# A change to a kernel

A Trainium2 kernel in raw Bass. Each change is traced through the code before it is run; then its result is given, and at the end why.

## The inputs

From the reference program:

~~~python
D_MODEL = 1024
BATCH = 1
SEQ = 1024
DEPTH = 2
DEC_BATCH = 8
DEC_SEQ = 16
PAST_LEN = 256
CHUNK = 64
N_MIXERS = 2
N_S5_LAYERS = (DEPTH + 1) // 2
N_MLSTM_LAYERS = DEPTH // 2
S5_GROUP_CH = 16
S5_GROUPS = D_MODEL // S5_GROUP_CH
S5_STATE = 64
MLSTM_PROJ = 2
MLSTM_INNER = MLSTM_PROJ * D_MODEL
MLSTM_HEADS = 4
MLSTM_HEAD_DIM = MLSTM_INNER // MLSTM_HEADS
MLSTM_CONV = 4
QKV_BLOCK = 4
N_QKV_BLOCKS = MLSTM_INNER // QKV_BLOCK
D_FF = 2816
FFN_CONV = 3
NORM_EPS = 1e-6
LN_EPS = 1e-5
F_BIAS_LO = 3.0
F_BIAS_HI = 6.0
kernel_name = "s5_mlstm_interleaved_streaming_step"
~~~

The reference program's inputs, by name, type and shape:

~~~text
x_prompt: float32 [1, 1024, 1024]
x_sample: float32 [8, 16, 1024]
state_s5_re: float32 [1, 8, 64, 64]
state_s5_im: float32 [1, 8, 64, 64]
state_mlstm_C: float32 [1, 8, 4, 512, 512]
state_mlstm_n: float32 [1, 8, 4, 512]
state_mlstm_m: float32 [1, 8, 4]
state_mlstm_conv: float32 [1, 8, 3, 2048]
state_ffn_conv: float32 [2, 8, 2, 5632]
norm_g: float32 [2, 4, 1024]
s5_A_re: float32 [1, 64, 64]
s5_A_im: float32 [1, 64, 64]
s5_log_dt: float32 [1, 64]
s5_B_re: float32 [1, 64, 64, 16]
s5_B_im: float32 [1, 64, 64, 16]
s5_C_re: float32 [1, 64, 16, 64]
s5_C_im: float32 [1, 64, 16, 64]
s5_D: float32 [1, 1024]
s5_w_glu: float32 [1, 1024, 2048]
mlstm_w_up: float32 [1, 1024, 4096]
mlstm_conv_w: float32 [1, 4, 2048]
mlstm_conv_b: float32 [1, 2048]
mlstm_wq: float32 [1, 512, 4, 4]
mlstm_wk: float32 [1, 512, 4, 4]
mlstm_wv: float32 [1, 512, 4, 4]
mlstm_w_gate: float32 [1, 6144, 8]
mlstm_b_gate: float32 [1, 8]
mlstm_norm_g: float32 [1, 2048]
mlstm_skip: float32 [1, 2048]
mlstm_w_down: float32 [1, 2048, 1024]
ffn_w_up: float32 [2, 1024, 5632]
ffn_conv_w: float32 [2, 3, 5632]
ffn_conv_b: float32 [2, 5632]
ffn_w_down: float32 [2, 2816, 1024]
~~~

## The kernel

This version passes the check below. Parts that the changes do not touch are left out, as marked.

~~~python
from collections import namedtuple
from contextlib import ExitStack
import numpy as np
import concourse.bass as bass
from concourse import mybir
F32 = mybir.dt.float32
F32R = mybir.dt.float32r
I32 = mybir.dt.int32
ALU = mybir.AluOpType
ACT = mybir.ActivationFunctionType
AX = mybir.AxisListType
P = 128
D = 1024
KD = D // P
SEQ, STREAMS, STEPS = 1024, 8, 16
T = SEQ + STREAMS * STEPS
NB = 3
# ... lines 18 to 22 left out
SC = STREAMS * STEPS // L
SH = STEPS // L
PAIRS = GROUPS // 2
BATCH = 8
# ... lines 27 to 30 left out
INNER, HEADS, DH = 2048, 4, 512
IT = INNER // P
HT = DH // P
# ... lines 34 to 40 left out
class Env:
    def __init__(self, nc, outer):
        self.nc, self.outer, self.scope = nc, outer, outer
        self.count, self.held = 0, []
# ... lines 45 to 47 left out
    def at(self, name, shape, where, dt=F32):
        self.count += 1
        return self.nc.alloc_sbuf_tensor_at(f"{name}_{self.count}", list(shape), dt, offset=where)
    def sem(self, name):
        self.count += 1
        handle = self.nc.alloc_semaphore(name=f"{name}_{self.count}")
        self.held.append(handle)
        return handle
# ... lines 56 to 62 left out
class Link:
    def __init__(self, eng, sem):
        self.eng, self.sem, self.n = eng, sem, 0
# ... lines 66 to 71 left out
    env.ident = env.sb("ident", [P, P])
    env.ones = env.sb("ones", [P, P])
    env.cst = env.sb("cst", [P, 4])
# ... lines 75 to 87 left out
    env.eps, env.ln_eps, env.half_pi = env.cst[:, 0:1], env.cst[:, 1:2], env.cst[:, 2:3]
class Chain:
    def __init__(self, eng, sem):
        self.eng, self.sem, self.n = eng, sem, 0
    def mark(self, ins):
        self.n += 1
# ... lines 94 to 100 stand in the diff
SLOTS = SH + 1 + SJ + 1
CW = PC + SC
def s5(env, i, x_dram, h_head, h_rest, outs):
    nc, bank = env.nc, env.bank
    H4, NBAT = 4, PAIRS // 4
    HALVES = 2 * NBAT
    us_d, z_d = env.dram("us_d", [P, D]), env.dram("z_d", [NBAT, P, 8, CW])
    def at(name, shape, where, dt=F32):
        env.count += 1
        return nc.alloc_sbuf_tensor_at(f"{name}_{env.count}", list(shape), dt, offset=where)
    spot, places = S5_BASE, {}
# ... lines 112 to 124 left out
    toep = [at(f"toep{k}", [P, 8, P], pl[w]) for k, w in enumerate(("toep0", "toep1", "ct"))]
# ... lines 126 to 131 left out
    prod = [at(f"prod{k}", [P, 2048], pl[w]) for k, w in enumerate(("t0", "t1", "bar0", "wt0"))]
# ... lines 133 to 136 left out
    wt = [at(f"wt{k}", [P, 2, BATCH, P], w) for k, w in enumerate((pl["wt0"], pl["z0"], pl["z0"] + 8192, pl["bar0"]))]
# ... lines 138 to 151 left out
    last, fin_s = at("last", [P, 2, STREAMS, PAIRS], pl["brow"]), at("fin_s", [P, 2, 2, P], pl["brow"] + 2048)
    fin_p = at("fin_p", [PAIRS, 2, P], pl["w"])
    sem = env.sem
# ... lines 155 to 187 left out
    with nc.Block() as block:
# ... lines 189 to 228 left out
        def _(pool):
            for k, b in enumerate((i["s5_B_re"], i["s5_B_im"])):
# ... lines 231 to 246 left out
            for k in range(4):
                row = slice(32 * k, 32 * k + SC)
                pool.tensor_copy(us[row, :, :, :], us_raw[row, :, :].rearrange("p j (g c) -> p g j c", c=CH)).then_inc(us_laid, 1)
# ... lines 250 to 265 left out
            def rest(b):
                pool.wait_ge(headed, 3 * b + 3)
                for dst, head, tokens in zip(spread_of(h_rest, b), spread_of(h_head, b), tokens_of(b)):
                    m = pool.tensor_tensor(dst, tokens, head.bitcast(F32), ALU.subtract)
# ... lines 270 to 406 left out
        def _(act):
            for k, c in enumerate((i["s5_C_re"], i["s5_C_im"])):
                act.dma_start(crow[:, k, :, :], c[0].rearrange("g c n -> (g c) n").rearrange("(q r) n -> r q n", r=P)).then_inc(c_in, 16)
            for k, h in enumerate((i["state_s5_re"], i["state_s5_im"])):
# ... lines 411 to 449 left out
            for p in range(PAIRS):
                act.wait_ge(summed, p + 1)
                sums = bank[4 + p % 4][:, 0:2 * CW].rearrange("n (r c) -> n r c", r=2)
                act.activation(st[:, :, 0:SH, p, :], sums[:, :, 0:SC].rearrange("n r (h s) -> n r h s", s=STREAMS), ACT.Copy)
                act.activation(st[:, :, SH + 2:, p, :], sums[:, :, SC:].rearrange("n r (j g) -> n r j g", g=SG), ACT.Copy).then_inc(left, 1)
# ... lines 455 to 476 left out
            def heads(b):
                act.wait_ge(z_moved[b % 2], 80 * (b // 2 + 1) + (48 if b == NBAT - 1 else 0))
                act.wait_ge(z_moved_pool[b % 2], 48 * (b // 2 + 1 - (b == NBAT - 1)))
                for dst, tokens in zip(spread_of(h_head, b), tokens_of(b)):
                    act.activation(dst, tokens, ACT.Copy).then_inc(headed, 1)
# ... lines 482 to 497 left out
        def _(dve):
# ... lines 499 to 579 left out
            for n in range(PAIRS // BATCH):
                ps, dst = slice(BATCH * n, BATCH * n + BATCH), bar[n % 2]
# ... lines 582 to 585 left out
                dve.tensor_copy(dst[:, :, :, L - 1, :], bb[:, :, ps, :]).then_inc(barred, 1)
                t = [x[:, 0:BATCH * (L - 1) * CH].rearrange("p (q j c) -> p q j c", j=L - 1, c=CH) for x in (btmp, otmp)]
                by = [bcast(pwr[:, r, :, ps].rearrange("p j q -> p q j"), 3, CH) for r in range(2)]
                for o in range(2):
                    mark(tt(dst[:, o, :, 0:L - 1, :], bcast(bb[:, o, ps, :], 2, L - 1), by[0], ALU.mult))
                    mark(tt(t[o], bcast(bb[:, 1 - o, ps, :], 2, L - 1), by[1], ALU.mult))
                sync()
                for o in range(2):
                    out = dst[:, o, :, 0:L - 1, :]
# ... lines 595 to 637 left out
            def sweep(ps, n):
                row = lambda k: st[:, :, k, ps, :].rearrange("p r q g -> p r (q g)")
# ... lines 640 to 643 left out
                for j in range(1, SJ):
                    advance(row(SH + 1 + j), row(SH + 2 + j), by, kind)
# ... lines 646 to 671 left out
            def sweep_samples():
                row = lambda c: st[:, :, SH - c, :, :].rearrange("p r q s -> p r (q s)")
                kind = prod[1][:, 0:1024].rearrange("p (k r m) -> p k r m", k=2, r=2)
                by = tab[:, :, :, :, :].rearrange("p k r q g -> p k r (q g)")
                for c in range(SH):
                    advance(row(c), row(c + 1), by, kind)
# ... lines 678 to 682 left out
            for k, size in enumerate(PARTS):
# ... lines 684 to 693 left out
            for b in range(NBAT - 2, NBAT):
                dve.wait_ge(headed, 3 * b + 3)
                for dst, head, tokens in zip(spread_of(h_rest, b), spread_of(h_head, b), tokens_of(b)):
                    dve.tensor_tensor(dst, tokens, head.bitcast(F32), ALU.subtract)
PAIRS_PART = [k for k, size in enumerate(PARTS) for _ in range(size // 4)]
def held(eng, counter):
    eng.sem_inc(counter, 1)
class Weights:
    def __init__(self, env):
        self.raw = [env.sb(f"w_raw{k}", [P, D]) for k in range(2)]
        self.head = [env.sb(f"w_head{k}", [P, D], F32R) for k in range(2)]
        self.rest = [env.sb(f"w_rest{k}", [P, D], F32R) for k in range(2)]
        self.landed = [env.sem(f"w_landed{k}") for k in range(2)]
        self.rounded, self.split, self.used = env.sem("w_rounded"), env.sem("w_split"), env.sem("w_used")
        self.freed = env.sem("w_freed")
    def load(self, sp, n, slot, src, first=False):
# ... lines 710 to 713 left out
    def _arrived(self, eng, n, slot, first):
        eng.wait_ge(self.landed[slot], 8 * n + 16 - 8 * slot)
        if not first:
            eng.wait_ge(self.used, n - 1)
    def round(self, act, n, slot, first=False):
        self._arrived(act, n, slot, first)
        act.activation(self.head[slot][:, :], self.raw[slot][:, :], ACT.Copy).then_inc(self.rounded, 1)
    def subtract(self, dve, n, slot, first=False):
# ... lines 722 to 727 left out
def up_tile(pe, env, n, slot, x_head, x_rest, banks):
# ... lines 729 to 731 left out
        for lhs, rhs, first, last in ((w.head, x_head, k == 0, False), (w.head, x_rest, False, False),
                                      (w.rest, x_head, False, k == KD - 1)):
# ... lines 734 to 736 left out
    m.then_inc(w.used, 1)
# ... lines 738 to 740 left out
        env.scope = scope
# ... lines 742 to 759 left out
    head = taps - 1
    return u[:, 0:head + SEQ], u[:, head + SEQ:width].rearrange("p (s t) -> p s t", s=STREAMS)
class Renewal:
    COUNT = STREAMS * HEADS
# ... lines 764 to 777 stand in the diff
    def unit(self, b, n):
        return b * 3 + (n // 2 - 1)
    def half(self, b, n):
# ... lines 781 to 789 stand in the diff
        return whole.rearrange("(p e t) k -> p e t k", e=2, t=2)[:, n % 2, :, :]
    def inside(self, b, n):
        return not isinstance(b, int) or 0 <= 6 * b + n - 2 < self.HALVES
# ... lines 793 to 799 stand in the diff
        sp.dma_start(self.room[n % 2][:, :, :], self.rows_of(self.old, b, n)).then_inc(self.old_in[n % 2], 16)
    def store(self, sp, b, n):
        sp.wait_ge(self.renewed, self.half(b, n) + 1)
        sp.dma_start(self.rows_of(self.new, b, n), self.room[n % 2][:, :, :]).then_inc(self.stored[n % 2], 16)
    def sync(self, sp, b, p, n):
# ... lines 805 to 808 left out
        if self.inside(b, n - 3):
            self.load(sp, b, n - 3)
    def ended(self, sp):
        for k in range(2):
            sp.wait_ge(self.stored[k], 16 * self.COUNT)
# ... lines 814 to 823 stand in the diff
        by = self.decay[:, u:u + 1] if isinstance(u, int) else self.decay[:, bass.ds(u, 1)]
        dve.wait_ge(self.old_in[n % 2], (u + 1) * 16)
        dve.wait_ge(self.grown, self.half(b, n) + 1)
        dve.scalar_tensor_tensor(out=room[:, :, :], in0=room[:, :, :], scalar=by, in1=self.sums[:, :].rearrange("p (t k) -> p t k", t=2),
                                 op0=ALU.mult, op1=ALU.add).then_inc(self.renewed, 1)
# ... lines 829 to 835 left out
FRONT_ROOM = S5_BASE + 69344
class Norm:
    def __init__(self, env, f, x_dram, post, pre, h_head, h_rest, x, sq, wide, small, gathers=0):
        self.env, self.f, self.x_dram, self.post, self.pre = env, f, x_dram, post, pre
        self.h_head, self.h_rest, self.x, self.sq, self.wide = h_head, h_rest, x, sq, wide
        self.root, self.inv = small[0:2], small[2:4]
        sem = env.sem
        self.x_in, self.stored, self.split, self.renewed = ([sem(f"{n}{c}") for c in range(NB)] for n in ("x_in", "stored", "split", "renewed"))
        self.squared, self.summed, self.rooted, self.inverted = (sem(n) for n in ("squared", "summed", "rooted", "inverted"))
        self.widened, self.spread_, self.used = (sem(n) for n in ("widened", "spread", "used"))
        self.scaled, self.headed = (sem(n) for n in ("scaled", "headed"))
        self.gathered, self.gathers = sem("gathered"), gathers
# ... lines 848 to 856 left out
    def store(self, eng, c, k):
        eng.wait_ge(self.renewed[c], k + 1)
        eng.dma_start(self.rows_of(c)[:, 2 * k:2 * k + 2, :], self.x[c][:, 2 * k:2 * k + 2, :]).then_inc(self.stored[c], 16)
    def squares(self, act, g, k0, k1, ready=None, at=0):
        c, r = self.place(g)
        for k in range(k0, k1):
# ... lines 863 to 874 left out
            if r == 1:
                act.wait_ge(self.renewed[c], k + 1)
# ... lines 877 to 892 left out
    def sums(self, pe, g):
# ... lines 894 to 919 left out
    def spread(self, pe, g):
        pe.wait_ge(self.widened, g + 1)
        if g:
            pe.wait_ge(self.used, g)
# ... lines 924 to 934 left out
    def renew(self, eng, g, k):
# ... lines 936 to 938 left out
        eng.tensor_tensor(x, x, self.pair(self.f, k, c), ALU.add).then_inc(self.renewed[c], 1)
    def scale(self, dve, g, k0, k1, rests=False, renews=True):
# ... lines 941 to 955 left out
        if k1 == KD:
            dve.wait_ge(self.scaled, KD * g + KD)
            dve.sem_inc(self.used, 1)
# ... lines 959 to 965 left out
class Setup:
    def __init__(self, env, i, par, m_par, gate_w, stack, m_stack, c, g4):
        self.i, self.env, self.par, self.m_par, self.gate_w = i, env, par, m_par, gate_w
        self.stack, self.m_stack, self.c, self.g4 = stack, m_stack, c, g4
        self.stack_in, self.m_in, self.c_in, self.g_in, self.turned, self.done, self.formed = (env.sem(n) for n in (
            "stack_in", "m_in", "c_in", "g_in", "turned", "done", "formed"))
    def stacks(self, sp):
        i, r = self.i, 0
        for src in (i["state_ffn_conv"][0].rearrange("s h m -> (s h) m"), i["ffn_conv_w"][0], i["ffn_conv_b"][0:1, :]):
# ... lines 975 to 978 left out
        for src in (i["state_mlstm_conv"][0].rearrange("s h m -> (s h) m"), i["mlstm_conv_w"][0], i["mlstm_conv_b"][0:1, :],
                    i["mlstm_norm_g"][0:1, :], i["mlstm_skip"][0:1, :]):
            sp.dma_start(self.m_stack[r:r + src.shape[0], :], src).then_inc(self.m_in, 16)
            r += src.shape[0]
    def cells(self, sp):
        for k, wt in enumerate(("mlstm_wq", "mlstm_wk", "mlstm_wv")):
# ... lines 985 to 991 left out
    def tensor(self, pe):
# ... lines 993 to 995 left out
        for b, (t0, n) in enumerate(self.BATCHES):
# ... lines 997 to 1004 left out
    def vector(self, dve):
        bank, rows = self.env.bank, self.stack.shape[0]
        for b, (t0, n) in enumerate(self.BATCHES):
# ... lines 1008 to 1033 left out
class Glu:
    def __init__(self, env, w_glu, x_head, x_rest, f, gate):
        self.env, self.w, self.f, self.gate = env, env.w, f, gate
        self.x_head, self.x_rest = x_head, x_rest
        self.src = w_glu[0].rearrange("(k p) m -> p k m", p=P)
        self.gated, self.free = env.sem("gated"), env.sem("free")
        env.units += 2 * NB * KD
# ... lines 1041 to 1046 left out
    def tensor(self, pe, i):
        for h in range(2):
# ... lines 1049 to 1051 left out
            products(pe, self.pair(i)[h], self.w, h, self.x_head, self.x_rest, i // KD).then_inc(self.w.used, 1)
    def scalar(self, act, i):
        act.wait_ge(self.w.used, 2 * i + 1)
# ... lines 1055 to 1057 left out
    def vector(self, dve, i):
        dve.wait_ge(self.w.used, 2 * i + 2)
# ... lines 1060 to 1063 left out
class Ffn:
    H = FTAPS - 1
    TAP, BIAS = STREAMS * H, STREAMS * H + FTAPS
    def __init__(self, env, w_up, w_down, par, tails, x_head, x_rest, f, u, cv, a_head, a_rest, renewal=None, rooms_free=None):
        self.renewal, self.rooms_free = renewal, rooms_free
        self.env, self.w, self.banks, self.n0 = env, env.w, [env.bank[0:NB], env.bank[NB:2 * NB]], env.units
        self.up_src = w_up.rearrange("(k p) m -> p k m", p=P)
        self.down_src = w_down.rearrange("(t p) m -> p t m", p=P)
        self.par, self.tails, self.x_head, self.x_rest, self.f = par, tails, x_head, x_rest, f
        self.u, self.cv, self.a_head, self.a_rest = u, cv, a_head, a_rest
        self.ready, self.halo, self.evac, self.saved, self.conved = (env.sem(n) for n in ("ready", "halo", "evac", "saved", "conved"))
        self.gelued, self.acted, self.headed, self.rested = (env.sem(n) for n in ("gelued", "acted", "headed", "rested"))
        self.come, self.upped, self.down, self.added, self.tap, self.closing = (env.sem(n) for n in (
            "come", "upped", "down", "added", "tap", "closing"))
        self.seq = [halo_views(u[k], FTAPS, UW) for k in range(2)]
        self.last = self.n0 + 6 * FBLOCKS - 2
        env.units = self.last + 2
    def tile_of(self, b, k):
        return b * 2 + (k // 2 + FT * (k % 2))
    def at(self, ap, tile, lo, hi):
        return ap[:, tile, lo:hi] if isinstance(tile, int) else \
            ap[:, bass.ds(tile, 1), lo:hi].rearrange("p o r -> p (o r)")
# ... lines 1086 to 1094 left out
    def sync(self, sp):
        w, renewal = self.w, self.renewal
        def body(b, p_, n):
            start = isinstance(b, int) and b == 0
            for k in range(4):
# ... lines 1100 to 1102 left out
                if renewal and not start:
                    renewal.sync(sp, b, p_, k)
            if renewal and start:
                self.rooms_free(sp)
                for k in range(4):
                    renewal.sync(sp, b, p_, renewal.turn_of(b, k))
            if not start:
                downs(b - 1, 1 - p_, n + 4)
        def downs(b, p_, n, first=4):
            for h in range(2):
                rows = self.down_src[:, 2 * b:2 * b + 2, :] if isinstance(b, int) else self.down_src[:, bass.ds(b * 2, 2), :]
                w.load(sp, n + h, h, rows[:, :, 4 * P * h:4 * P * h + 4 * P])
                if renewal:
                    renewal.sync(sp, b + 1, 1 - p_, first + h)
        self.blocks(sp, body)
        downs(FBLOCKS - 1, (FBLOCKS - 1) % 2, self.last, 0)
        if renewal:
            for n in (2, 3):
                renewal.sync(sp, FBLOCKS, FBLOCKS % 2, n)
            renewal.ended(sp)
# ... lines 1123 to 1137 left out
    def first_up(self, pe, k, c, h_ready):
# ... lines 1139 to 1141 left out
        m.then_inc(self.upped if c < NB - 1 else self.w.used, 1)
    def tensor(self, pe):
        w, banks, renewal = self.w, self.banks, self.renewal
        def body(b, par_, n):
            start = isinstance(b, int) and b == 0
            if renewal and start:
                renewal.tensor(pe, b, par_, 2)
            for k in range(2 if start else 0, 4):
                w.ready(pe, n + k)
                for c in range(NB):
# ... lines 1152 to 1160 left out
                    m.then_inc(self.upped if c < NB - 1 else w.used, 1)
                    if renewal and start and (k, c) in ((2, 0), (3, 0), (3, 2)):
                        renewal.tensor(pe, b, par_, k + 1 + (c == 2))
                if renewal and not start:
                    renewal.tensor(pe, b, par_, k)
            if not isinstance(b, int) or b:
                downs(b - 1, 1 - par_, n + 4, b)
        def downs(b, s, n, ups):
            pe.wait_ge(self.headed, b * 2 + 2)
            pe.wait_ge(self.rested, b * 2 + 2)
            for m in range(KD):
                if m % 4 == 0:
                    w.ready(pe, n + m // 4)
                for c in range(NB):
# ... lines 1175 to 1178 left out
                    self.down_products(pe, banks[m % 2][c], s, c, m).then_inc(w.used if m % 4 == 3 and c == NB - 1 else self.down, 1)
                if renewal and m % 4 == 3:
                    renewal.tensor(pe, ups, 1 - s, 4 + m // 4)
# ... lines 1182 to 1191 left out
    def last_down(self, pe, c, m, ring):
# ... lines 1193 to 1200 left out
        ins.then_inc(self.w.used if c == NB - 1 and m % 4 == 3 else self.closing, 1)
    def last_add(self, dve, c, m, ring):
        j = KD * c + m
        if c == NB - 1 and m % 4 == 3:
            dve.wait_ge(self.w.used, self.last + m // 4 + 1)
# ... lines 1206 to 1209 left out
    def scalar(self, act):
# ... lines 1211 to 1222 left out
        def body(b, p_, n):
            start = isinstance(b, int) and b == 0
            if start:
                for c in range(NB):
                    for k in range(2):
                        if c < NB - 1:
                            act.wait_ge(self.upped, 2 * c + k + 1)
                        else:
                            act.wait_ge(w.used, n + (k + 1))
# ... lines 1232 to 1234 left out
            for k in range(4):
                g, i = k % 2, k // 2
                if not start or k >= 2:
# ... lines 1238 to 1241 left out
                    for c in range(NB):
                        if c < NB - 1:
                            act.wait_ge(self.upped, b * (4 * (NB - 1)) + ((NB - 1) * k + c + 1))
                        else:
                            act.wait_ge(w.used, n + (k + 1))
# ... lines 1247 to 1249 left out
                if g == 1:
# ... lines 1251 to 1253 left out
                    if not isinstance(b, int) or b >= 2:
                        act.wait_ge(w.used, n)
# ... lines 1256 to 1260 left out
    def vector(self, dve):
        H, TAP, w, cv, par, seq, f = self.H, self.TAP, self.w, self.cv, self.par, self.seq, self.f
        dve.wait_ge(self.ready, 2)
        def body(b, p_, n):
            start = isinstance(b, int) and b == 0
            for k in range(4):
# ... lines 1267 to 1283 left out
                if self.renewal:
                    self.renewal.vector(dve, b, self.renewal.turn_of(b, k))
# ... lines 1286 to 1296 left out
        def adds(b, n, m0, m1):
            for m in range(m0, m1):
                for c in range(NB):
                    if m % 4 == 3 and c == NB - 1:
                        dve.wait_ge(w.used, n + (m // 4 + 1))
# ... lines 1302 to 1308 left out
                if m % 4 == 3:
                    w.subtract(dve, n + (2 + m // 4), m // 4)
                    if self.renewal:
                        self.renewal.vector(dve, b + 1, 4 + m // 4)
        self.blocks(dve, body)
class Up:
    def __init__(self, env, w_up, par, tails, gate_w, b_gate, x_head, x_rest, xm_d, xc_d, sz_d, gates, u, xm, xc, sz, gs, bg):
        self.env, self.w, self.banks, self.n0 = env, env.w, [env.bank[0:NB], env.bank[NB:2 * NB]], env.units
        env.units += 2 * IT
        self.src = w_up[0].rearrange("(k p) m -> p k m", p=P)
        self.par, self.tails, self.gate_w, self.b_gate, self.x_head, self.x_rest = par, tails, gate_w, b_gate, x_head, x_rest
        self.xm_d, self.xc_d, self.sz_d, self.gates = xm_d, xc_d, sz_d, gates
        self.u, self.xm, self.xc, self.sz, self.gs, self.bg = u, xm, xc, sz, gs, bg
        self.ready, self.evac, self.filled, self.conved, self.silued, self.zed, self.gated, self.tap, self.all_in, self.bias_in = (
            env.sem(n) for n in ("ready", "evac", "filled", "conved", "silued", "zed", "gated", "tap", "all_in", "bias_in"))
        self.copied = env.sem("copied")
        self.x_out = [env.sem(f"x_out{k}") for k in range(2)]
        self.z_out = [env.sem(f"z_out{k}") for k in range(2)]
        self.up, self.us_ = halo_views(u, MTAPS, UM)
        self.acc = [env.bank[6 + c % 2][32 * c:32 * c + 2 * HEADS, 0:TB] for c in range(NB)]
# ... lines 1329 to 1341 left out
    def sync(self, sp):
        w, past = self.w, self.past
        def store(dst, s, sem, out, j, p_):
            sp.wait_ge(sem, j + 1)
            held(sp, w.freed)
            sp.dma_start(dst[j] if isinstance(j, int) else dst[bass.ds(j, 1)].rearrange("o p t -> (o p) t"),
# ... lines 1348 to 1384 left out
    def first_up(self, pe, h, c, h_ready):
# ... lines 1386 to 1388 left out
        if c == NB - 1:
            m.then_inc(self.w.used, 1)
# ... lines 1391 to 1411 left out
    def scalar(self, act):
        w, past, par, xm, xc, sz, banks = self.w, self.past, self.par, self.xm, self.xc, self.sz, self.banks
        def body(j, p_, n, first, last):
            act.wait_ge(w.used, n + 1)
# ... lines 1416 to 1428 left out
            act.wait_ge(w.used, n + 2)
# ... lines 1430 to 1462 left out
def front(env, i, x_head, x_rest, x_res, m_par, gates, tails, m_tails, xm_d, xc_d, sz_d):
# ... lines 1464 to 1473 left out
    a_head = [env.at(f"a_head{k}", [P, 2, T], a, F32R) for k, a in enumerate((A0, A1))]
    a_rest = [env.at(f"a_rest{k}", [P, 2, T], a + 9216, F32R) for k, a in enumerate((A0, A1))]
# ... lines 1476 to 1491 left out
    xm = [env.at(f"xm{k}", [P, T], a) for k, a in enumerate((A0, A0 + 13824))]
    xc = [env.at(f"xc{k}", [P, T], a) for k, a in enumerate((A0 + 4608, U0 + 4736))]
    sz = [env.at(f"sz{k}", [P, T], a) for k, a in enumerate((A0 + 9216, U0 + 9344))]
# ... lines 1495 to 1498 left out
    with nc.Block() as block:
# ... lines 1500 to 1512 left out
        def _(pool):
# ... lines 1514 to 1532 left out
            pool.wait_ge(w.used, ffn_.last)
# ... lines 1534 to 1555 left out
        def _(pe):
            for k in range(steps):
# ... lines 1558 to 1562 left out
                if c and m in (1, 5):
                    norm1.sums(pe, g + m // 4)
# ... lines 1565 to 1570 left out
            norm1.sums(pe, 4)
# ... lines 1572 to 1575 left out
            norm1.sums(pe, 5)
# ... lines 1577 to 1580 left out
            for c in range(NB):
                for m in range(KD):
                    ffn_.last_down(pe, c, m, 6)
                    if (c, m) == (1, 1):
                        norm2.sums(pe, 0)
                    if (c, m) == (1, 3):
                        norm2.spread(pe, 0)
                    if (c, m) == (2, 0):
                        norm2.sums(pe, 1)
                    if (c, m) == (2, 2):
                        norm2.spread(pe, 1)
                        norm2.sums(pe, 2)
# ... lines 1593 to 1598 left out
            norm2.sums(pe, 3)
            norm2.sums(pe, 4)
# ... lines 1601 to 1605 left out
            norm2.sums(pe, 5)
# ... lines 1607 to 1609 left out
            pe.wait_ge(norm2.used, 6)
            up.tensor(pe)
        @block.scalar
        def _(act):
# ... lines 1614 to 1635 left out
            act.wait_ge(w.used, ffn_.last)
# ... lines 1637 to 1725 left out
class Room:
    HEAD = 3 * DH + 2 * P
    def __init__(self, env):
        self.inputs, self.turns = env.sb("inputs", [P, HEADS * self.HEAD]), env.sb("turns", [P, 2 * T])
        self.joins, self.row = env.sb("joins", [P, 4, DH]), env.sb("row", [P, 2 * (DH + 1)])
        self.sc = [env.sb(f"sc{k}", [P, P]) for k in range(4)]
Stage = namedtuple("Stage", "sync gpsimd tensor scalar vector taken number finished bd_made rows_out")
class PromptCell:
    def __init__(self, env, bd, room, gates):
        self.bd = bd
        two = lambda n, shape: [env.sb(f"{n}{k}", shape) for k in range(2)]
        part = lambda n, size: [room.inputs[:, room.HEAD * h + n:room.HEAD * h + n + size] for h in range(HEADS)]
        self.xc, self.xm, self.sz = ([four(a) for a in part(DH * n, DH)] for n in range(3))
        self.row = part(3 * DH, 2 * P)
        self.q, self.kw = ([four(room.turns[:, DH * (2 * n + k):DH * (2 * n + k) + DH]) for k in range(2)] for n in range(2))
        self.t1, self.qa = ([four(room.joins[:, 2 * n + k, :]) for k in range(2)] for n in range(2))
        self.v = [room.row[:, (DH + 1) * k:(DH + 1) * k + DH + 1] for k in range(2)]
        self.e, self.em, self.sc = room.sc[0:2], room.sc[2:4], two("p_sc", [P, P])
        self.h = [four(gates[:, DH * k:DH * k + DH]) for k in range(2)]
        self.stats, self.mv, self.small = two("p_stats", [P, 6]), two("p_mv", [P, 2]), two("p_small", [P, 4])
# ... lines 1746 to 1762 left out
def mlstm_prompt(env, cell, streams, par, rows_d, cols, tri, xm_d, xc_d, sz_d, hs, space, c_out, n_out):
# ... lines 1764 to 1766 left out
    with ExitStack() as scope:
        env.scope = scope
# ... lines 1769 to 1778 left out
        turn = bank[0]
# ... lines 1780 to 1800 left out
        def ge(eng, sem, c, h, times=1, plus=0):
# ... lines 1802 to 1809 left out
        with nc.Block() as block:
            @block.sync
            def _(sp):
                streams.sync(sp)
                def body(c, h):
# ... lines 1815 to 1817 left out
                    for dst, src in ((cell.xc, xc_d), (cell.xm, xm_d), (cell.sz, sz_d)):
                        sp.dma_start(dst[h][:, :, :], src.rearrange("k p t -> p k t")[:, HT * h:HT * h + HT, cut(c)]).then_inc(x_in[h], 16)
                    src = rows_d[h, c] if isinstance(c, int) else rows_d[h, bass.ds(c, 1)].rearrange("o k t -> (o k) t")
                    sp.dma_start(cell.row[h][:, :], src.rearrange("k t -> (k t)").partition_broadcast(P)).then_inc(x_in[h], 16)
# ... lines 1822 to 1883 left out
            def _(act):
                def keys(c, h):
# ... lines 1886 to 1893 left out
                    act.activation(cell.v[y][:, 0:DH], bank[2][:, :], ACT.Copy).then_inc(vcopied, 1)
# ... lines 1895 to 1898 left out
                def body(c, h):
# ... lines 1900 to 1902 left out
                    act.activation(flat(cell.h[y]), wide(5 * h)[:, 0:DH], ACT.Copy, scale=cell.small[y][:, 1:2]).then_inc(rowed, 1)
# ... lines 1904 to 1908 left out
            def _(pool):
# ... lines 1910 to 1913 left out
                def early():
                    for y in range(2):
                        pool.memset(cell.v[y][:, DH:W], 1.0).then_inc(ready, 1)
# ... lines 1917 to 1933 left out
            def _(dve):
# ... lines 1935 to 1937 left out
                def exponents(c, h):
# ... lines 1939 to 1942 left out
                    dve.tensor_scalar(cell.e[y][:, :], cell.row[h][:, 0:P], col(c, 0, h), 0.0, ALU.add, ALU.min).then_inc(exp_in, 1)
# ... lines 1944 to 1959 left out
                def body(c, h):
# ... lines 1961 to 1963 left out
                    dve.tensor_scalar(m[:, 0:1], num[:, DH:W], col(c, 1, h), None, ALU.max).then_inc(bounded, 1)
# ... lines 1965 to 2000 left out
        with ExitStack() as inner:
# ... lines 2002 to 2019 left out
            def store(eng, p):
                for n in range(p, BLOCKS, 2):
                    eng.wait_ge(kept_c[p], n // 2 + 1)
                    eng.dma_start(c_out[0, 0, n // HT, P * (n % HT):P * (n % HT) + P, :], out[n % R]).then_inc(s_c[n % R], 16)
# ... lines 2024 to 2062 left out
def mlstm_streams(env, room, i, f, hs, bd, gates, cols, tri, halos, par, rows_d, xm_d, xc_d, sz_d, vk_d, decay, m_out_p, m_out_s, n_out):
    nc, bank = env.nc, env.bank
    H, SR, NBK, QUAD = HEADS, STREAMS * HEADS, P // QB, STREAMS // 2
    ROOMS, SETS = 4, 4
    last = slice(SEQ, T)
# ... lines 2068 to 2092 left out
    row = room.row[:, 0:H * 2 * P].rearrange("p (h t) -> p h t", h=H)
# ... lines 2094 to 2111 left out
    stacks = [f_flat[0:halos[0][0].shape[2], 0:2 * FT * P],
              room.joins[0:halos[1][0].shape[2], :, :].rearrange("r k t -> r (k t)")]
    batches = [(k, n) for k, (src, tiles, stores) in enumerate(halos) for n in range(tiles // 4)]
# ... lines 2115 to 2120 left out
    number = {job: n for n, job in enumerate(JOBS)}
# ... lines 2122 to 2174 left out
    def sync(sp):
# ... lines 2176 to 2181 left out
        def inputs(h):
            for dst, src in ((xc, xc_d), (xm, xm_d)):
                sp.dma_start(four(dst[h % 2]), src.rearrange("k p t -> p k t")[:, HT * h:HT * h + HT, last]).then_inc(x_in[h % 2], 16)
        def closing_inputs(h):
            for dst, src in ((y_xc, xc_d), (y_sz, sz_d)):
                sp.dma_start(four(dst[h]), src.rearrange("k p t -> p k t")[:, HT * h:HT * h + HT, last]).then_inc(y_in[h], 16)
        for k, wt in enumerate(("mlstm_wq", "mlstm_wk", "mlstm_wv")):
# ... lines 2189 to 2222 left out
    def gpsimd(pool, early):
# ... lines 2224 to 2249 left out
        def halo_stores(k):
            pool.wait_ge(copied, TAILS if k == 0 else len(batches))
            for dst, r in halos[k][2]:
                pool.dma_start(dst, stacks[k][r:r + dst.shape[0], :]).then_inc(halo_out[k], 16)
# ... lines 2254 to 2270 left out
        for h in range(H):
            pool.dma_start(row[:, h, :], rows_d[h, PCH].rearrange("k t -> (k t)").partition_broadcast(P)).then_inc(row_in, 16)
# ... lines 2273 to 2282 left out
        def write(h):
            pool.wait_ge(v_split, h + 1)
            pool.wait_ge(k_split, h + 1)
            for r, parts in enumerate(((v_head, v_head, v_rest), (k_head, k_rest, k_head))):
                for j, part in enumerate(parts):
                    pool.dma_start(vk_d[:, h, j, :, r, :], part[h]).then_inc(wrote, 16)
# ... lines 2289 to 2324 left out
    def tensor(pe, early):
        for n, (k, r) in enumerate(batches):
# ... lines 2327 to 2347 left out
        def keys(h):
# ... lines 2349 to 2351 left out
        def values(h):
# ... lines 2353 to 2373 left out
        def columns():
# ... lines 2375 to 2378 left out
            for k, src in enumerate((t0, keep)):
# ... lines 2380 to 2414 left out
        def turn(n):
            pe.wait_ge(c_in[n % ROOMS], 16 * (n // ROOMS + 1))
            for k in range(HT):
                if n:
                    evicted(pe, n - 1, k)
                else:
                    pe.wait_ge(copied, min(12 + k + 1, len(batches)))
                for t in range(HT):
                    ins = pe.transpose(tile_of(bank[k], t), tile_of(craw[n % ROOMS][t], k), env.ident[:, :])
                ins.then_inc(turned, 1)
# ... lines 2425 to 2438 left out
        keys(0)
        for n in range(SR):
            turn(n)
            if n and n % QUAD == 0:
                meet(n // QUAD - 1)
            if n == 0:
                values(0)
# ... lines 2446 to 2448 left out
            if n == 2:
                keys(1)
                key_rows(1)
            if n == 3:
                values(1)
# ... lines 2454 to 2460 left out
            if n == 6:
                queries(2)
                keys(2)
            if n == 7:
                key_rows(2)
                values(2)
# ... lines 2467 to 2469 left out
            if n == 9:
                queries(3)
                keys(3)
            if n == 10:
                key_rows(3)
                values(3)
# ... lines 2476 to 2501 left out
    def scalar(act):
# ... lines 2503 to 2516 left out
        def keys(h):
# ... lines 2518 to 2564 left out
        keys(0)
        for n in range(SR):
# ... lines 2567 to 2577 left out
            if n == 2:
                keys(1)
                key_rows(1)
            if n == 6:
                queries(2)
                keys(2)
# ... lines 2584 to 2588 left out
            if n == 9:
                queries(3)
                keys(3)
# ... lines 2592 to 2617 left out
    def vector(dve, early):
        link = Link(dve, env.sem("link"))
        tt, ts, stt = dve.tensor_tensor, dve.tensor_scalar, dve.scalar_tensor_tensor
        scale = float(DH) ** -0.5
# ... lines 2622 to 2624 left out
        def values(h):
# ... lines 2626 to 2642 left out
        def exponent(h):
            over(dve, masked_e, h - 1)
            ts(e[h % 2], row[:, h, 0:P], cols[:, PCH, 0, h:h + 1], 0.0, ALU.add, ALU.min).then_inc(exp_in, 1)
# ... lines 2646 to 2696 left out
        for n in range(SR):
# ... lines 2698 to 2700 left out
            if n == 0:
                values(0)
# ... lines 2703 to 2708 left out
            if n == 3:
                values(1)
# ... lines 2711 to 2730 left out
            if n == 7:
                values(2)
# ... lines 2733 to 2746 left out
            if n == 10:
                values(3)
# ... lines 2749 to 2760 left out
            if n == 14:
# ... lines 2762 to 2764 left out
                dve.tensor_copy(decay.rearrange("p (s h) -> p h s", h=H), row[:, :, P + STEPS - 1::STEPS]).then_inc(decayed, 1)
# ... lines 2766 to 2796 left out
            if n == 21:
                key_rest(2)
                last_weights(3)
                for k in range(HT):
                    ins = tt(nn[:, k, :, :], n_view[:, k, :, :].rearrange("p s h -> p h s"), row[:, :, P + STEPS - 1::STEPS], ALU.mult)
# ... lines 2802 to 2844 left out
class Down:
    PAIRS, RING, BANKS = IT // 2, 14, 6
    def __init__(self, env, w_down, hs, hs_rest, f, ring):
        self.env, self.w, self.hs, self.hs_rest, self.f, self.ring = env, env.w, hs, hs_rest, f, ring
        self.src = w_down[0].rearrange("(k p) m -> p k m", p=P)
        self.headed, self.split, self.freed, self.kept = (env.sem(n) for n in ("headed", "split", "freed", "kept"))
        env.units += 2 * NB * KD
# ... lines 2852 to 2860 left out
    def heads(self, act, q):
        if q >= self.RING:
            c, j = divmod(q - self.RING, self.PAIRS)
            if j % 4 == 3:
                act.wait_ge(self.w.used, 2 * (KD * c + KD - 1) + j // 4 + 1)
# ... lines 2866 to 2872 left out
    def tensor(self, pe, i):
        c, m = divmod(i, KD)
        out = self.env.bank[i % self.BANKS]
        for h in range(2):
# ... lines 2877 to 2879 left out
            for j in range(4 * h, 4 * h + 4):
# ... lines 2881 to 2889 left out
                if j % 4 == 3:
                    ins.then_inc(self.w.used, 1)
                elif m == KD - 1:
                    ins.then_inc(self.freed, 1)
    def evict(self, act, i):
        c, m = divmod(i, KD)
        act.wait_ge(self.w.used, 2 * i + 2)
        act.activation(self.f[:, m, TB * c:TB * c + TB], self.env.bank[i % self.BANKS][:, 0:TB], ACT.Copy).then_inc(self.kept, 1)
class Params:
    BATCHES = ((0, 25), (25, 2 * FT - 25))
    def __init__(self, env, srcs, par, stack):
        self.env, self.srcs, self.par, self.stack = env, srcs, par, stack
        self.stack_in, self.turned, self.done = env.sem("stack_in"), env.sem("turned"), env.sem("done")
    def sync(self, sp):
        r = 0
        for src in self.srcs:
            sp.dma_start(self.stack[r:r + src.shape[0], :], src).then_inc(self.stack_in, 16)
            r += src.shape[0]
    def tensor(self, pe):
        bank, rows = self.env.bank, self.stack.shape[0]
        pe.wait_ge(self.stack_in, 16 * len(self.srcs))
        for b, (t0, n) in enumerate(self.BATCHES):
# ... lines 2912 to 2915 left out
    def vector(self, dve):
        rows = self.stack.shape[0]
        for b, (t0, n) in enumerate(self.BATCHES):
            dve.wait_ge(self.turned, b + 1)
            dve.tensor_copy(self.par[:, t0:t0 + n, :].rearrange("p t r -> p (t r)"), self.env.bank[6 + b][:, 0:rows * n]).then_inc(self.done, 1)
class Rows:
# ... lines 2922 to 2926 left out
    def __init__(self, env, norm, tails, rows, stack, y_prompt, y_sample, stores):
        self.env, self.norm, self.tails, self.rows, self.stack, self.stores = env, norm, tails, rows, stack, stores
        self.y = [y_prompt[0], y_sample.rearrange("s j d -> (s j) d")]
        self.turned, self.by_act, self.by_dve, self.stored = (env.sem(n) for n in ("turned", "by_act", "by_dve", "stored"))
# ... lines 2931 to 2938 left out
    def tensor(self, pe, j0, j1):
        ident = self.env.ident
        for j in range(j0, j1):
# ... lines 2942 to 2944 left out
            if j < self.TURNS:
                c, h, r = self.place(j)
                pe.wait_ge(self.norm.renewed[c], 2 * h + 2)
# ... lines 2948 to 2971 left out
    def sync(self, sp):
        for j in range(self.TURNS):
            self.copied(sp, j)
            c, h, r = self.place(j)
            dst = self.y[0][P * r:P * r + P, :] if r < SEQ // P else self.y[1]
            sp.dma_start(dst[:, DH * h:DH * h + DH], self.rows[:, j, :]).then_inc(self.stored, 16)
        for j in range(self.TURNS + self.BATCHES - 2, self.TURNS + self.BATCHES):
            self.copied(sp, j)
        for dst, r in self.stores:
            sp.dma_start(dst, self.stack[r:r + dst.shape[0], :]).then_inc(self.stored, 16)
        sp.wait_ge(self.stored, 16 * (self.TURNS + len(self.stores)))
HS_AT, BACK_ROOM = S5_BASE - 36736, S5_BASE + 68256
RING_AT = BACK_ROOM
X_AT = RING_AT + 2 * Down.RING * 4 * TB
SQ_AT = X_AT + 4 * KD * TB
UV_AT = BACK_ROOM
# ... lines 2988 to 2994 stand in the diff
    par = env.sb("par", [P, 2 * FT, STREAMS * (FTAPS - 1) + FTAPS + 1])
    tails = env.sb("tails", [P, 2 * FT, (STREAMS + 1) * (FTAPS - 1)])
    assert nc.sbuf_base <= BACK_ROOM
    x_head, x_rest = env.at("x_head", [P, KD, T], HS_AT, F32R), env.at("x_rest", [P, KD, T], HS_AT + 4 * KD * T, F32R)
    big = lambda name, a: env.at(name, [P, KD, TB], a)
    pairs = lambda a: [env.at(f"sq{k}", [P, 2, TB], a + 3072 * k) for k in range(3)]
    wides = lambda a: [env.at(f"wide{k}", [P, TB // P, P], a + 1536 * k) for k in range(2)]
    small = [env.at(f"small{k}", [P, TB // P], SMALL_AT + 32 * k) for k in range(4)]
    down = Down(env, i["mlstm_w_down"], hs, env.at("hs_rest", [P, IT, T], HS_AT, F32R), f, env.at("ring", [P, 2 * Down.RING, TB], RING_AT, F32R))
    x_lone, x_far = big("x_lone", X_AT), big("x_far", RING_AT + 4 * TB * 20)
    norm3 = Norm(env, f, x_res, 5, 6, x_head, x_rest, [x_lone, x_lone, x_far], pairs(SQ_AT), wides(SQ_AT + 9216), small, 4)
    params = Params(env, (i["state_ffn_conv"][1].rearrange("s h m -> (s h) m"), i["ffn_conv_w"][1], i["ffn_conv_b"][1:2, :]), par,
                    env.at("stack", [STREAMS * (FTAPS - 1) + FTAPS + 1, 2 * FT * P], X_AT))
    u = [env.at(f"u{k}", [P, UW], UV_AT + 4704 * k) for k in range(2)]
    cv = [env.at(f"cv{k}", [P, T], UV_AT + 9408 + 4608 * k) for k in range(2)]
# ... lines 3010 to 3018 stand in the diff
    out = Rows(env, norm4, tails, rows, env.at("stack", [(STREAMS + 1) * (FTAPS - 1), 2 * FT * P], A1_AT), y_prompt, y_sample,
               ((s_tails.rearrange("s h m -> (s h) m"), 0), (p_tails, STREAMS * (FTAPS - 1))))
    whole = 16 * (KD // 2)
    with nc.Block() as block:
        @block.sync
# ... lines 3024 to 3031 left out
        def _(pool):
# ... lines 3033 to 3040 left out
            pool.wait_ge(norm3.used, 2)
            for k in range(KD // 2):
                norm3.load(pool, 1, k)
            pool.wait_ge(w.used, 4 * KD)
            for k in range(KD // 2):
                norm3.load(pool, 2, k)
# ... lines 3047 to 3052 stand in the diff
                pool.wait_ge(norm3.stored[c], whole)
            pool.wait_ge(w.used, ffn_.last - 2)
            for c in range(NB):
                for k in range(KD // 2):
                    norm4.load(pool, c, k)
# ... lines 3058 to 3062 left out
        def _(pe):
            for k in range(steps):
# ... lines 3065 to 3068 left out
                if c and m in (1, 5):
                    if k == KD + 1:
                        pe.wait_ge(params.done, 2)
                    norm3.sums(pe, 2 * c - 2 + m // 4)
# ... lines 3073 to 3077 left out
            norm3.sums(pe, 4)
# ... lines 3079 to 3083 left out
            norm3.sums(pe, 5)
# ... lines 3085 to 3087 left out
            pe.wait_ge(norm3.used, 2 * NB)
            ffn_.tensor(pe)
            for c in range(NB):
                for m in range(KD):
                    ffn_.last_down(pe, c, m, 4)
                    if (c, m) == (1, 4):
                        pe.wait_ge(renewal.renewed, renewal.HALVES)
                        norm4.sums(pe, 0)
                    if (c, m) == (1, 7):
                        norm4.spread(pe, 0)
                    if (c, m) == (2, 4):
                        norm4.sums(pe, 1)
# ... lines 3100 to 3102 left out
            norm4.sums(pe, 2)
# ... lines 3104 to 3107 left out
        def _(act):
# ... lines 3109 to 3143 left out
            act.wait_ge(w.used, ffn_.last)
            for k in range(2):
                act.wait_ge(renewal.stored[k], 16 * renewal.COUNT)
            out.scalar(act)
        @block.vector
        def _(dve):
# ... lines 3150 to 3214 left out
            for k in range(2):
                dve.wait_ge(renewal.stored[k], 16 * renewal.COUNT)
            out.vector(dve)
def program(nc, i, o):
    (y_prompt, y_sample, p_re, p_im, p_c, p_n, p_m, p_mconv, p_fconv,
     s_re, s_im, s_c, s_n, s_m, s_mconv, s_fconv) = o
    with ExitStack() as outer:
        env = Env(nc, outer)
        env.pair = [outer.enter_context(nc.psum_tensor(f"pair{k}", [P, 1024], F32)) for k in range(4)]
        env.bank = [env.pair[k // 2][:, 512 * (k % 2):512 * (k % 2) + 512] for k in range(8)]
        constants(env)
        env.gains = env.sb("gains", [P, KD, 8])
# ... lines 3227 to 3230 left out
        vk_d = env.dram("vk_d", [STREAMS, HEADS, 3, STEPS, 2, DH])
# ... lines 3232 to 3251 left out
        env.scope = mixer
        f, decay = env.sb("f", [P, KD, T]), env.sb("decay", [P, STREAMS * HEADS])
        passed = outer.enter_context(ExitStack())
        env.scope = passed
        hs = env.sb("hs", [P, IT, T])
        with ExitStack() as scope:
# ... lines 3258 to 3262 left out
            room = Room(env)
            streams = mlstm_streams(env, room, i, f, hs, bd, gates, cols, tri,
                                    ((tails, 2 * FT, [(s_fconv[0].rearrange("s h m -> (s h) m"), 0), (p_fconv[0, 0], STREAMS * (FTAPS - 1))]),
                                     (m_tails, IT, [(s_mconv[0].rearrange("s h m -> (s h) m"), 0), (p_mconv[0, 0], STREAMS * MH)])),
                                    par, rows_d, xm_d, xc_d, sz_d, vk_d, decay[:, :], p_m, s_m, s_n)
            mlstm_prompt(env, PromptCell(env, bd, room, gates), streams, par, rows_d, cols, tri, xm_d, xc_d, sz_d, hs, f, p_c, p_n)
# ... lines 3269 to 3271 left out
        env.scope, env.units = passed, 0
        env.w = Weights(env)
        back(env, i, f, hs, x_res, (i["state_mlstm_C"], s_c, vk_d, decay), y_prompt, y_sample, s_fconv[1], p_fconv[1, 0])
# ... lines 3275 to 3298 left out
    (2, 8, 2, 5632),
]
def kernel(**inputs):
    import numpy as _np
# ... lines 3303 to 3309 stand in the diff
        arrays[f"in_{name}_dram"] = a
        ins[name] = nc.dram_tensor(f"in_{name}_dram", a.shape, _mybir.dt.from_np(a.dtype), kind="ExternalInput").ap()
    for i, shape in enumerate(_OUTS):
        outs.append(nc.dram_tensor(f"out_{i}_dram", shape, _mybir.dt.float32, kind="ExternalOutput").ap())
# ... lines 3314 to 3316 left out
~~~

## The check

Each version is built for the chip and then run in the instruction-level simulator with its race detector on. The run must end, and the outputs must be finite and agree with the reference within bounds. A version can fail by a data race, a semaphore race, a deadlock, NaN or inf, wrong values, a read of memory that it has not written, or a refusal by the build. The simulator fills memory that was never written with NaN and refuses most reads of bytes that still belong to an earlier tile. The race detector takes semaphore waits and drains, with what follows from them, as order. Queue order serves between TensorE's matmuls and transposes, except in the row-tile case below; on another engine it does not order a compute instruction's write after an earlier compute instruction's read, whatever the distance. It also counts as data races, when nothing orders them, two engines on one PSUM bank and 32-partition quadrant, reads included; two matmuls from different row tiles of one tiling mode into one bank and quadrant; and two Pool instructions in which different Q7 cores both read or both write the same 16 partitions, the cores being counted from each operand's start partition. A wait on an engine's compute instruction covers its earlier compute instructions. Most reads of SBUF or PSUM bytes last written under another tensor's name are refused, padding included.

## Change 1, to the kernel above

~~~diff
--- before.py
+++ after.py
@@ -94,7 +94,7 @@
         ins.then_inc(self.sem, 1)
     def sync(self):
         self.eng.wait_ge(self.sem, self.n)
-S5_BASE = 91552
+S5_BASE = 83360
 X_HEAD_AT, X_REST_AT = S5_BASE - 2 * KD * T * 4, S5_BASE - KD * T * 4
 SJ, SG = 16, PC // 16
 PARTS = (16, 16)
@@ -764,14 +764,14 @@
     HALVES = 2 * COUNT
     MARKS = 3
     S3 = 3 * STEPS
-    def __init__(self, env, C_in, c_out, vk_d, decay, room, vk):
-        self.env, self.decay, self.room, self.vk = env, decay, room, vk
+    def __init__(self, env, C_in, c_out, vk_d, decay, room, values, keys):
+        self.env, self.decay, self.room, self.values, self.keys = env, decay, room, values, keys
         self.old = C_in.rearrange("o s h v k -> (o s h) v k")
         self.new = c_out.rearrange("o s h v k -> (o s h) v k")
         self.vk_d = vk_d.rearrange("s h j i m d -> (s h) (j i) (m d)")
         self.old_in, self.stored = ([env.sem(f"{n}{k}") for k in range(2)] for n in ("old_in", "stored"))
         self.vk_in = [env.sem(f"vk_in{k}") for k in range(self.MARKS)]
-        self.grown, self.renewed = env.sem("grown"), env.sem("renewed")
+        self.grown, self.renewed, self.padded = env.sem("grown"), env.sem("renewed"), env.sem("padded")
         self.sums = env.pair[3]
     def turn_of(self, b, k):
         return k + 2 if isinstance(b, int) and b == 0 else k
@@ -781,9 +781,14 @@
         return b * 6 + (n - 2)
     def mark(self, n):
         return self.vk_in[(n // 2 - 1) % self.MARKS]
+    def turn(self, p, n):
+        return (p + n // 2 + 1) % 2
     def row(self, p, n):
-        first = 64 * ((p + n // 2 + 1) % 2)
+        first = 64 * self.turn(p, n)
         return slice(first, first + self.S3)
+    def pad(self, pool):
+        for a in (*self.values, *self.keys):
+            pool.memset(a[:, :].bitcast(F32), 0.0).then_inc(self.padded, 1)
     def rows_of(self, a, b, n):
         u = self.unit(b, n)
         whole = a[u] if isinstance(u, int) else a[bass.ds(u, 1)].rearrange("o v k -> (o v) k")
@@ -793,7 +798,9 @@
     def load_parts(self, sp, b, p, n):
         u = self.unit(b, n)
         src = self.vk_d[u] if isinstance(u, int) else self.vk_d[bass.ds(u, 1)].rearrange("o r m -> (o r) m")
-        sp.dma_start(self.vk[self.row(p, n), :, :].bitcast(F32).rearrange("p m d -> p (m d)"), src).then_inc(self.mark(n), 16)
+        row = self.row(p, n)
+        for m, dst in enumerate((self.values[self.turn(p, n)], self.keys[self.turn(p, n)])):
+            sp.dma_start(dst[row, :].bitcast(F32), src[:, DH * m:DH * m + DH]).then_inc(self.mark(n), 16)
     def load(self, sp, b, n):
         if not isinstance(b, int) or 6 * b + n - 2 >= 2:
             sp.wait_ge(self.stored[n % 2], self.unit(b, n) * 16)
@@ -814,10 +821,11 @@
     def tensor(self, pe, b, p, n):
         if not isinstance(b, int) or 6 * b + n - 2 > 0:
             pe.wait_ge(self.renewed, self.half(b, n))
-        pe.wait_ge(self.mark(n), (b + ((n // 2 - 1) // self.MARKS + 1)) * 16)
+        pe.wait_ge(self.mark(n), (b + ((n // 2 - 1) // self.MARKS + 1)) * 32)
         for q in range(2):
-            t, row = 2 * (n % 2) + q, self.row(p, n)
-            m = pe.matmul(self.sums[:, DH * q:DH * q + DH], self.vk[row, 0, P * t:P * t + P], self.vk[row, 1, :], start=True, stop=True)
+            t = 2 * (n % 2) + q
+            m = pe.matmul(self.sums[:, DH * q:DH * q + DH], self.values[self.turn(p, n)][:, P * t:P * t + P], self.keys[self.turn(p, n)][:, :],
+                          start=True, stop=True)
         m.then_inc(self.grown, 1)
     def vector(self, dve, b, n):
         room, u = self.room[n % 2], self.unit(b, n)
@@ -2988,7 +2996,7 @@
 A0_AT = UV_AT + 18624
 A1_AT = A0_AT + 18432
 C_AT = A1_AT + 20064
-SMALL_AT = C_AT + 12288
+SMALL_AT = C_AT + 16384
 def back(env, i, f, hs, x_res, states, y_prompt, y_sample, s_tails, p_tails):
     nc, w = env.nc, env.w
     steps = NB * KD
@@ -3010,9 +3018,10 @@
     a_head = [env.at(f"a_head{k}", [P, 2, T], a, F32R) for k, a in enumerate((A0_AT, A1_AT))]
     a_rest = [env.at(f"a_rest{k}", [P, 2, T], a + 9216, F32R) for k, a in enumerate((A0_AT, A1_AT))]
     renewal = Renewal(env, *states, [env.at(f"c_room{k}", [P, 2, DH], C_AT + 4096 * k) for k in range(2)],
-                      env.at("vk", [P, 2, DH], C_AT + 8192, F32R))
+                      [env.at(f"values{k}", [P, DH], C_AT + 8192 + 2048 * k, F32R) for k in range(2)],
+                      [env.at(f"keys{k}", [P, DH], C_AT + 12288 + 2048 * k, F32R) for k in range(2)])
     ffn_ = Ffn(env, i["ffn_w_up"][1], i["ffn_w_down"][1], par, tails, x_head, x_rest, f, u, cv, a_head, a_rest, renewal,
-               lambda sp: sp.wait_ge(norm3.used, 2 * NB))
+               lambda sp: sp.wait_ge(renewal.padded, 4))
     xs = [big(f"x{c}", HS_AT + 4 * KD * TB * c) for c in range(NB)]
     norm4 = Norm(env, f, x_res, 7, None, None, None, xs, pairs(UV_AT), wides(UV_AT + 9216), small, 2)
     rows = env.at("rows", [P, Rows.TURNS, DH], HS_AT + 4 * KD * T)
@@ -3047,6 +3056,8 @@
             paced(norm3.store, 1, 21)
             for k in range(KD // 2):
                 norm3.store(pool, 2, k)
+            pool.wait_ge(norm3.used, 2 * NB)
+            renewal.pad(pool)
             pool.wait_ge(w.used, 2 * steps)
             ffn_.pool(pool)
             for c in (1, 2):
@@ -3303,7 +3314,7 @@
     import concourse.bacc as _bacc
     from concourse import mybir as _mybir
     from concourse.bass_utils import run_bass_kernel_spmd as _run
-    nc = _bacc.Bacc("TRN2", target_bir_lowering=False, num_devices=1)
+    nc = _bacc.Bacc("TRN2", target_bir_lowering=False, num_devices=1, dynamic_dma_scratch_size=8192)
     arrays, ins, outs = {}, {}, []
     for name in _INS:
         a = _np.ascontiguousarray(inputs[name])
~~~

### Trace

1. The diff, in order.
 - `S5_BASE` 91552 → 83360, so every placement derived from it moves down 8192 bytes.
 - `Renewal.__init__`: the single `vk` becomes lists `values` and `keys`, plus a new semaphore `padded`.
 - New `turn(p, n)`; `row` uses it; new `pad` issues four Pool memsets.
 - `load_parts`: one DMA becomes two, both on `mark(n)`.
 - `tensor`: the wait is scaled by 32, and operands become full 128-row tiles.
 - `SMALL_AT` is 4096 further from `C_AT`.
 - `back`: four [P, 512] F32R tiles at C_AT+8192, +10240, +12288 and +14336; `rooms_free` waits for `padded` 4.
 - Pool in `back`: waits `norm3.used` 6, pads, then waits `w.used`.
 - `Bacc(..., dynamic_dma_scratch_size=8192)`.

2. Space at the top, in bytes. BACK_ROOM = 83360+68256 = 151616. A0_AT = 170240, A1_AT = 188672, C_AT = 208736, SMALL_AT = 225120. The last small tile starts at +96 and takes 12 bytes (TB//P = 3), so the end is 225228. The partition holds 229376. The earlier layout ended at 229216+108 = 229324, which fits only if the 16 KiB scratch lies at the low end. Space at the top closes.

3. Space at the bottom: do tensors placed by `env.sb` still meet the absolute ones? X_HEAD_AT was 91552−73728 = 17824 = 16384+1440; it is now 9632 = 8192+1440. The visible constants (512+512+16) and `gains` (256) fit in 1440. `f` is 36864 and `decay` 128: 8192+1440+36992 = 46624, and HS_AT = 83360−36736 = 46624, equal to the base of `hs`. After it: hs 73728, six weight tiles 24576, par 44·20·4 = 3520, tails 44·18·4 = 3168; 46624+104992 = 151616, exactly BACK_ROOM, so `assert nc.sbuf_base <= BACK_ROOM` holds. The 8192 shift agrees with the scratch halving from the 16 KiB the Trainium skill gives on its SBUF page.

4. Is half the scratch enough for Pool's DMAs? The debugging-hangs page of the Trainium skill warns that too many descriptors for the carveout hang the Pool queue. Visible Pool DMAs are moderate: the row broadcasts give 128 runs of 1 KiB, and the halo stores are up to 24 rows of long runs. The two `s5_B` loads are left out beyond their loop header, as are the z moves. No printed DMA is shown to exceed the smaller ring; this stays a residual risk and not a finding.

5. Constructor arity. `*states` gives C_in, c_out, vk_d, decay; then rooms, values, keys. That is seven for seven parameters. `self.vk` has no remaining printed reader. One more semaphore is added; the total cannot be formed.

6. Slots. `turn(p, n)` is (p + n//2 + 1) % 2. Block 0: n=2 → unit 0, turn 0; n=4 → unit 1, turn 1. Block 1 (p=1): n=2 → unit 3, turn 1. Turn equals unit parity. Last unit 31: b=10, p=0, n=4 → turn 1. Could `p` be a runtime value that cannot index a list? `row` already built a plain `slice(first, first + 48)` from it, while runtime values go through `bass.ds`; it is a Python integer.

7. Data rows. Turn 0 writes rows 0..47 of values0 and keys0; turn 1 writes rows 64..111 of values1 and keys1. No later load touches the other rows of a slot, so rows 48..127 of slot 0 and 0..63, 112..127 of slot 1 remain zero. The contraction over 128 partitions adds only 0·0. Operand shapes: lhsT [128,128], rhs [128,512], out 512 fp32 in one bank of `pair[3]`. Legal, and each q has its own bank.

8. DMA source. `src` is [48, 1024] with columns (m d). Columns 0:512 are m=0, which `write` fills from the `v_head, v_head, v_rest` parts, and 512:1024 are keys. Old code used `vk[row, 0]` as lhsT and `vk[row, 1]` as rhs; the same pairing results.

9. Counting. Each unit puts 2·16 on its mark. Unit 0: mark 0, PE waits (0+0+1)·32 = 32. Unit 3 (b=1, n=2): 64. For block 0, n=8 would be (8//2−1)//3 = 1, i.e. 64, also unit 3 on mark 0. Unit 31: mark 1, b=10: 11·32 = 352; units 1, 4, …, 31 are eleven loads, 352. Exact. Can unit u+3's increments fill u's wait? Its slot is the one of u+1, whose reuse must follow u+1's matmuls, hence PE's wait for u. The DMA page's warning on sharing a semaphore between two in-flight DMAs is met because the wait takes the full sum of both. The loads' placement within `sync` (lines 805 to 808) is partly left out but unaltered, and each new slot has the reuse distance of the old row range.

10. Do the memsets run before the DMAs and matmuls? `pad` gives `padded` 4 increments. SP at block 0 does `self.rooms_free(sp)`, i.e. waits 4, before the first `renewal.sync`. PE waits on marks incremented by DMAs issued after that. So memset → padded → DMA → mark → PE is a chain. The untouched zero rows are written under the tile's own name, through `.bitcast(F32)` as the old DMA was. Closed.

11. What did the padded bytes hold? Relative to BACK_ROOM the four tiles span 65312..73504. Ring ends at 43008; x_lone 43008..55296; sq 55296..64512; wide0 64512..66048; wide1 66048..67584; Params' stack 43008..65536. Overlaps: wide0, wide1 and 224 bytes of stack. Pool waits `norm3.used` 6. DVE raises it after `scaled` reaches its full count for g=5. Those scaled products need the spread of g=5, whose PE matmuls read the wide tile and follow all earlier spreads. The stack was read by PE transposes, and PE waits `params.done` 2 before the first sums. Both precede. `small` no longer adjoins the padded range: it begins at 73504.

12. `c_room` at 57120..65312 overlaps sq and wides. Its old guard was `norm3.used` 6 on SP; SP now waits `padded` 4, which follows Pool's own wait for `used` 6. The guard is inherited. Could `used` exceed 6 or be waited ambiguously? Six groups give one increment each.

13. Deadlock: Pool waits `used` 6 after its stores for chunk 2, ahead of `w.used` 48 and `ffn_.pool`. `used` 6 needs DVE, ACT and PE work on norm3, none of which visibly needs `ffn_.pool`; PE waits the same `used` 6 before `ffn_.tensor`, and DVE's `self.ready` wait is in the ffn's vector. SP's wait on `padded` replaces one on `used`, and Pool's pad needs nothing from SP's later loads. `w.used` 48 comes from Down, already finished. No cycle among printed lines.

14. Pool neighbours: the four memsets write disjoint tiles with equal partition starts, so no two Q7 cores share partitions. Pool on SBUF is legal.

15. The tail. Rows' stack at A1_AT is 22528 bytes and runs 2464 into c_room0, short of values0; ACT and DVE wait for `stored` first. The norm4 buffers at UV_AT and HS_AT do not meet the new tiles.

16. Weighing: no fault found. The riskiest new access is the first 128-row matmul reading pad rows in bytes that were wide0 and wide1; it is closed by `pool.wait_ge(norm3.used, 2 * NB)` with `sp.wait_ge(renewal.padded, 4)`. What remains is the halved scratch and the unseen Pool DMAs. The forecast is a pass.

Verdict before the run: it passes the check (chance of passing: 84 in 100).

### Result

The version passed the check. It also gave the right result on a Trainium2 chip.

## Why change 1 passed

A near version failed with a data race:

~~~text
RaceCondition: Single-core race (core 0)
READ(keys_516_17819) without proper synchronization with prior op WRITE(keys_516_17819) that updates vk_in1_522 to 32, but this READ only waited on vk_in1_522 >= 0 since its last clear or decrement (32 increments before that are not counted). The prior op is SDMA packets on HWDGE queue of SP (qSPDynamicHW) engines 0,1,2,3,4,5,6,7,8,9,10,11,12,13,14,15 (#571 on engine 0).
[cut]
~~~

From that version to this one:

~~~diff
--- before.py
+++ after.py
@@ -788,5 +788,5 @@
         return slice(first, first + self.S3)
     def pad(self, pool):
-        for a in (*self.values, self.keys):
+        for a in (*self.values, *self.keys):
             pool.memset(a[:, :].bitcast(F32), 0.0).then_inc(self.padded, 1)
     def rows_of(self, a, b, n):
@@ -800,5 +800,5 @@
         src = self.vk_d[u] if isinstance(u, int) else self.vk_d[bass.ds(u, 1)].rearrange("o r m -> (o r) m")
         row = self.row(p, n)
-        for m, dst in enumerate((self.values[self.turn(p, n)], self.keys)):
+        for m, dst in enumerate((self.values[self.turn(p, n)], self.keys[self.turn(p, n)])):
             sp.dma_start(dst[row, :].bitcast(F32), src[:, DH * m:DH * m + DH]).then_inc(self.mark(n), 16)
     def load(self, sp, b, n):
@@ -825,5 +825,5 @@
         for q in range(2):
             t = 2 * (n % 2) + q
-            m = pe.matmul(self.sums[:, DH * q:DH * q + DH], self.values[self.turn(p, n)][:, P * t:P * t + P], self.keys[:, :],
+            m = pe.matmul(self.sums[:, DH * q:DH * q + DH], self.values[self.turn(p, n)][:, P * t:P * t + P], self.keys[self.turn(p, n)][:, :],
                           start=True, stop=True)
         m.then_inc(self.grown, 1)
@@ -2997,5 +2997,5 @@
 A1_AT = A0_AT + 18432
 C_AT = A1_AT + 20064
-SMALL_AT = C_AT + 14336
+SMALL_AT = C_AT + 16384
 def back(env, i, f, hs, x_res, states, y_prompt, y_sample, s_tails, p_tails):
     nc, w = env.nc, env.w
@@ -3020,7 +3020,7 @@
     renewal = Renewal(env, *states, [env.at(f"c_room{k}", [P, 2, DH], C_AT + 4096 * k) for k in range(2)],
                       [env.at(f"values{k}", [P, DH], C_AT + 8192 + 2048 * k, F32R) for k in range(2)],
-                      env.at("keys", [P, DH], C_AT + 12288, F32R))
+                      [env.at(f"keys{k}", [P, DH], C_AT + 12288 + 2048 * k, F32R) for k in range(2)])
     ffn_ = Ffn(env, i["ffn_w_up"][1], i["ffn_w_down"][1], par, tails, x_head, x_rest, f, u, cv, a_head, a_rest, renewal,
-               lambda sp: sp.wait_ge(renewal.padded, 3))
+               lambda sp: sp.wait_ge(renewal.padded, 4))
     xs = [big(f"x{c}", HS_AT + 4 * KD * TB * c) for c in range(NB)]
     norm4 = Norm(env, f, x_res, 7, None, None, None, xs, pairs(UV_AT), wides(UV_AT + 9216), small, 2)
~~~

The change widens each matmul from 48 rows to all 128 rows of its operands. In the original, two units shared `vk`, but `row` kept unit 0 on rows 0..47 and unit 1 on rows 64..111, and the matmul read only `self.vk[row, ...]`. That row range kept one unit's load apart from the other unit's read.

A full-height read loses this protection. The near version split `values` by turn but kept a single `keys` and read `self.keys[:, :]`. The message names a read of `keys` against a DMA write that takes `vk_in1` to 32, while the read waited on that semaphore only for 0. The pair is likely unit 0's matmul, which waits on mark 0, and unit 1's load into rows 64..111. The message's rule decides: the read needs a wait covering that write. The code supplies none.

Here `self.keys[self.turn(p, n)]` gives adjacent units separate tiles in both the load and the matmul. A read then no longer covers rows that the adjacent unit's load writes. Its own unit's load is awaited at 32 per unit, and the pad precedes it through `padded`.

In the near version the foreign rows met zero rows of `values`, so finite keys would likely have left the sums unchanged. That version on the chip: not run.

The trace in hindsight. The forecast was right. Steps 6, 7 and 9 decided it: slots alternate by unit parity, the other rows stay zero, and the waits of 32, 64 and 352 match the loads. Recomputed, those numbers hold, as do the byte sums.

Step 11 is false in "`small` no longer adjoins the padded range": the range ends at 73504 relative to BACK_ROOM, and `small` begins at exactly 73504, touching without overlap. Step 12 is inexact in "overlaps sq and wides": relative to BACK_ROOM the `c_room` tiles end at 65312 and wide1 begins at 66048, so only wide0 is met, and the Params stack, which ends at 65536, is met as well.

Step 16 named the pad rows over old wide bytes as riskiest; the near run points instead to a full-height read of a tile shared between turns. Step 9's slot reuse rested on partly left-out lines, and step 4 left the halved scratch open. The pass in the simulator and the right result on the chip settle the scratch doubt for these inputs.

To carry over. When a matmul over a row range is widened to a whole zero-padded tile, check every load into any row of that tile, since a double buffer made of disjoint rows no longer separates the next unit's load from the current read. Zeros in the other operand do not order the accesses.
